# Transformer block: differential attention, retention, gated projections, MLP and final norm

A Trainium2 kernel in raw Bass, and a series of changes to it. Each change is traced through the code, then its result is given.

The sync queue streams weight tiles into two raw slots, and GpSimd splits each into a high and a low float32r part. The Tensor engine forms each product from three matmuls over these parts into PSUM banks that are used in turns; the Scalar engine takes the high part out of a bank, the Vector engine the low part. Loops run over the attention heads, over four retention heads with eight token tiles each, and over the MLP blocks. Every order between engines comes from semaphores, and the class Tally computes most thresholds in the loops as the turn number times the counts per turn plus the local count. In each retention turn the Vector engine copies one row of the table decay into dec, which both the Scalar and Vector engines read as scales, and a wait on o_free closes the turn.

## The inputs

The reference program's inputs, by name, type and shape:

~~~text
x: float32 [1, 1024, 1024]
meta_tokens: float32 [16, 1024]
norm_mix_g: float32 [1, 1024]
w_in: float32 [1, 1024, 11264]
da_lambda_q1: float32 [1, 64]
da_lambda_k1: float32 [1, 64]
da_lambda_q2: float32 [1, 64]
da_lambda_k2: float32 [1, 64]
da_head_g: float32 [1, 128]
w_proj_da: float32 [1, 1024, 1024]
w_proj_ret: float32 [1, 2048, 1024]
w_out: float32 [1, 1024, 1024]
norm_mlp_g: float32 [1, 1024]
w_up: float32 [1, 1024, 4096]
w_down: float32 [1, 4096, 1024]
final_norm_g: float32 [1024]
~~~

## The kernel

This version passes the check below. Parts that the changes do not touch are left out, as marked.

~~~python
import math
from contextlib import ExitStack, contextmanager
import numpy as np
import concourse.bass as bass
from concourse import mybir
F32 = mybir.dt.float32
F32R = mybir.dt.float32r
I32 = mybir.dt.int32
ALU = mybir.AluOpType
ACT = mybir.ActivationFunctionType
AX_X = mybir.AxisListType.X
P = 128
D = 1024
KT = D // P
META = 16
SEQ = 1024
L = META + SEQ
TT = SEQ // P
PAD = P - META
LP = PAD + L
BANK = 512
HALF = SEQ // 2
EPS = 1e-6
DA_HEADS = 8
DH = 64
LAM_INIT = 0.8 - 0.6 * math.exp(-0.3 * 0)
DA_SCALE = DH ** -0.5
RET_HEADS = 4
RDK = D // RET_HEADS
RDV = 2 * D // RET_HEADS
DKT = RDK // P
DVT = RDV // P
FF = 4 * D
FF_BLOCK = 4
N_BLOCKS = FF // P // FF_BLOCK
KV_PARTS = [(0, META + 3 * P), (META + 3 * P, META + 6 * P), (META + 6 * P, L)]
KV_TILES = [(0, 4), (4, 7), (7, 9)]
Q_PARTS = [(META, META + HALF), (META + HALF, L)]
T_DA = 3 * DA_HEADS
T_RET = 12 * RET_HEADS
T_RPROJ = 4 * RET_HEADS
T_RING = T_DA + T_RET + T_RPROJ + KT + 2 * KT + KT
T_ALL = T_RING + N_BLOCKS * 2 * FF_BLOCK
class Tally:
    def __init__(self):
        self.n, self.turn, self.per = 0, None, 0
    def next(self, k=1):
        self.n += k
        return self.value()
    def value(self, back=0):
        v = self.n - back
        assert v > 0
        return v if self.turn is None else self.turn * self.per + v
    def value16(self):
        v = 16 * self.n
        assert v > 0
        return v if self.turn is None else self.turn * (16 * self.per) + v
class Tallies:
    def __init__(self):
        self.of = {}
    def __getitem__(self, name):
        return self.of.setdefault(name, Tally())
    @contextmanager
    def loop(self, eng, turns, per):
        before = {}
        with eng.Fori(0, turns) as turn:
            for name in per:
                t = self[name]
                before[name] = t.n
                t.turn, t.per = turn, per[name]
            frozen = {k: t.n for k, t in self.of.items() if k not in per}
            yield turn
            for k, t in self.of.items():
                if k in before:
                    assert t.n - before[k] in (0, per[k]), (k, t.n - before[k], per[k])
                else:
                    assert t.n == frozen.get(k, 0), (k, t.n - frozen.get(k, 0), "missing")
        for name in per:
            t = self[name]
            t.turn = None
            t.n = before[name] + per[name] * turns
CONST_IN = 16 * 5
DA_TURN = {
    "w_split": 6, "w_used": 6, "proj_full": 16, "proj_hi": 10, "proj_free0": 8, "proj_free1": 8,
    "tr_full": 38, "tr_hi": 34, "tr_free0": 19, "tr_free1": 19, "sc_full": 56, "sc_free": 56,
    "nb": 16, "expd": 32, "a_ready": 16, "pv_full": 16, "pv_low": 16, "pv_free": 16,
    "y_ready": 4, "y_out0": 2, "y_out1": 2, "dve": 114,
}
RET_TURN = {
    "w_split": 12, "w_used": 12, "proj_full": 30, "proj_hi": 10, "proj_free0": 15, "proj_free1": 15,
    "tr_full": 20, "tr_hi": 12, "tr_free0": 10, "tr_free1": 10, "sk_full": 9, "k_hi": 8,
    "k_ready": 8, "st_full": 8, "st_free": 8, "s_hi": 8, "s_ready": 8, "p_mul": 8, "p_hi": 8,
    "p_ready": 8, "o_full": 8, "o_sq": 8, "o_free": 8, "g_sig": 8, "ry_out0": 4, "ry_out1": 4,
    "g_out0": 4, "g_out1": 4, "dve": 96, "dec": 1,
}
MLP_TURN = {
    "w_split": 8, "w_used": 8, "proj_full": 24, "proj_free0": 12, "proj_free1": 12,
    "f_sq": 8, "f_hi": 8, "f_lo": 8,
}
def key_pieces(i):
    n = META + P * (i + 1)
    return [(k, min(k + BANK, n)) for k in range(0, n, BANK)]
def block_groups(i):
    return [(k, min(k + 4, i + 2)) for k in range(0, i + 2, 4)]
def build(nc, t):
    ctx = ExitStack()
    with ctx:
        def sem(name):
            return ctx.enter_context(nc.semaphore(name))
        base = ctx.enter_context(nc.sbuf_tensor("map", [P, 53000], F32))
        origin = 16512
        def at(name, offset, shape, dtype=F32):
            size = int(np.prod(shape))
            assert offset + size <= 53000, (name, offset + size)
            return nc.alloc_sbuf_tensor_at(name, [P, *shape], dtype, offset=origin + 4 * offset)
        class Area:
            def __init__(self, start):
                self.at = start
            def take(self, name, shape, dtype=F32):
                here = self.at
                self.at += (int(np.prod(shape)) + 7) // 8 * 8
                return at(name, here, shape, dtype)
        keep = Area(0)
        ident = keep.take("ident", [P])
        ident_r = keep.take("ident_r", [P], F32R)
        vecs = keep.take("vecs", [2 * KT + 1])
        lamv = keep.take("lamv", [4, DH])
        small = keep.take("small", [96])
        decay = keep.take("decay", [RET_HEADS, P + 3])
        dec = keep.take("dec", [P + 3])
        raw = keep.take("raw", [2, D])
        w_hi = keep.take("w_hi", [2, D], F32R)
        w_lo = keep.take("w_lo", [2, D], F32R)
        u_at = keep.at
        u_hi = keep.take("u_hi", [KT, L], F32R)
        u_lo = keep.take("u_lo", [KT, L], F32R)
        work = keep.at
        ss = small[:, 0:9]
        rs = small[:, 9:18]
# ... lines 140 to 217 left out
        psum = ctx.enter_context(nc.psum_tensor("psum", [P, 8, BANK], F32))
        PROJ, TR, SC, PV = 0, 2, 4, 6
        SK, ST, OUT = 4, 5, 7
        class Named(dict):
            def __missing__(self, name):
                self[name] = sem(name)
                return self[name]
        S = Named()
        block = ctx.enter_context(nc.Block())
        @block.sync
        def _(sp):
            for i in range(2):
                sp.dma_start(raw[:, i, :], t["w"][i]).then_inc(S[f"raw_in{i}"], 16)
            with sp.Fori(1, T_ALL // 2) as pair:
                for i in range(2):
                    sp.wait_ge(S["w_split"], pair * 2 + i - 1)
                    sp.dma_start(raw[:, i, :], t["w"][pair * 2 + i]).then_inc(S[f"raw_in{i}"], 16)
        @block.gpsimd
        def _(pool):
            def split(slot, landed, n, hi, lo, apart=True):
                pool.wait_ge(S[f"raw_in{slot}"], landed)
                if apart:
                    pool.nop(nofuse=True)
                nc.gpsimd.tensor_copy(hi, raw[:, slot, :]).then_inc(S["w_hi"], 1)
                pool.wait_ge(S["w_hi"], n)
                nc.gpsimd.tensor_tensor(lo, raw[:, slot, :], hi.bitcast(F32), ALU.subtract)\
                    .then_inc(S["w_split"], 1)
            for i in range(2):
                split(i, 16, i + 1, w_hi[:, i, :], w_lo[:, i, :], apart=False)
            with pool.Fori(1, T_RING // 2) as pair:
                for i in range(2):
                    pool.wait_ge(S["w_used"], pair * 2 + i - 1)
                    split(i, pair * 16 + 16, pair * 2 + i + 1, w_hi[:, i, :], w_lo[:, i, :])
            def mlp_block(b, first):
                n0 = T_RING + (0 if first else 8 * b)
                for j in range(8):
                    if j < 4:
                        back = 2 if (first or j >= 2) else 6
                        hi, lo = w_hi[:, j % 2, :], w_lo[:, j % 2, :]
                    else:
                        back = 8
                        hi, lo = wd_hi[:, j - 4, :], wd_lo[:, j - 4, :]
                    if first:
                        pool.wait_ge(S["w_used"], T_RING + j + 1 - back)
                        split(j % 2, 16 * ((T_RING + j) // 2 + 1), T_RING + j + 1, hi, lo,
                              apart=False)
                    else:
                        pool.wait_ge(S["w_used"], b * 8 + (T_RING + j + 1 - back))
                        split(j % 2, b * 64 + 16 * ((T_RING + j) // 2 + 1),
                              b * 8 + (T_RING + j + 1), hi, lo)
            mlp_block(0, True)
            with pool.Fori(1, N_BLOCKS) as b:
                mlp_block(b, False)
        @block.tensor
        def _(pe):
            seen = Tallies()
            turn = [0, 0, 0]
            def product(out, st_hi, st_lo, mv_hi, mv_lo, first, last):
                nc.tensor.matmul(out, st_hi, mv_hi, start=first, stop=False)
                nc.tensor.matmul(out, st_hi, mv_lo, start=False, stop=False)
                return nc.tensor.matmul(out, st_lo, mv_hi, start=False, stop=last)
            def next_weights():
                pe.wait_ge(S["w_split"], seen["w_split"].next())
            def take_proj():
# ... lines 282 to 284 left out
                if free.n:
                    pe.wait_ge(S[f"proj_free{b}"], free.value())
                free.next()
                return PROJ + b
# ... lines 289 to 312 left out
            def all_free(name):
                for b in range(2):
                    pe.wait_ge(S[f"{name}{b}"], seen[f"{name}{b}"].value())
# ... lines 316 to 332 left out
            all_free("tr_free")
            pe.wait_ge(S["pads"], 2)
            tile = [0]
            def da_group(g):
                if g in (0, 3, 6):
                    next_weights()
                    tile[0] += 1
                first = 1 if g in (0, 3, 6) and tile[0] > 1 else 0
                part = KV_PARTS[g % 3] if g < 6 else Q_PARTS[g - 6]
                project((tile[0] - 1) % 2, u_hi, u_lo, part, first)
            def da_values(part):
                last = (turn[0] - 2) % 2
                pe.wait_ge(S[f"proj_free{last}"], seen[f"proj_free{last}"].value())
                b = take_tr()
                for j, tok in enumerate(range(*KV_TILES[part])):
# ... lines 348 to 375 left out
            def da_turn_y():
                pe.wait_ge(S["y_ready"], seen["y_ready"].next())
                b = take_tr()
                for j in range(4):
                    mm = nc.tensor.transpose(psum[:, b, j * P:(j + 1) * P], y_q[:, j, :], ident[:, :])
                mm.then_inc(S["tr_full"], 1)
            def da_values_sum(s):
# ... lines 383 to 394 left out
                mm.then_inc(S["pv_full"], 1)
            def da_step(s, prev=True, more=True):
                i = s % TT
                da_scores(s)
# ... lines 399 to 422 left out
            def ret_values(m, part):
                last = (turn[0] - 2) % 2
                pe.wait_ge(S[f"proj_free{last}"], seen[f"proj_free{last}"].value())
                b = take_tr()
                for j, tok in enumerate(range(*KV_TILES[part])):
# ... lines 428 to 430 left out
            def ret_turn_y(c):
                pe.wait_ge(S["o_free"], seen["o_free"].value())
                b = take_tr()
                for j in range(DVT):
                    mm = nc.tensor.transpose(psum[:, b, j * P:(j + 1) * P],
                                             o_n[:, c % 2, j * P:(j + 1) * P], ident[:, :])
                mm.then_inc(S["tr_full"], 1)
# ... lines 438 to 452 left out
            def ret_state(c):
                pe.wait_ge(S["k_ready"], seen["k_ready"].next())
                if seen["st_free"].n:
                    pe.wait_ge(S["st_free"], seen["st_free"].value())
                seen["st_free"].next()
                for d in range(DKT):
                    cols = slice(d * P, (d + 1) * P)
                    mm = product(psum[:, ST + d, :], kt_hi[:, cols], kt_lo[:, cols],
                                 rv_hi[:, c + 1, :], rv_lo[:, c + 1, :], True, True)
                mm.then_inc(S["st_full"], 1)
            def ret_out(c):
                q = slice(c * P, (c + 1) * P)
                if seen["o_free"].n:
                    pe.wait_ge(S["o_free"], seen["o_free"].value())
                seen["o_free"].next()
                pe.wait_ge(S["s_ready"], seen["s_ready"].next())
# ... lines 469 to 472 left out
                product(psum[:, OUT, :], p_hi[:, :], p_lo[:, :], rv_hi[:, c + 1, :],
                        rv_lo[:, c + 1, :], False, True).then_inc(S["o_full"], 1)
            pe.wait_ge(S["pads"], 3)
            with seen.loop(pe, RET_HEADS, RET_TURN):
                late = []
# ... lines 478 to 503 left out
                    def middle(c=c):
                        ret_out(c)
                        if c < TT - 1:
                            ret_state(c)
# ... lines 508 to 511 left out
            def operand_ready(n):
                pe.wait_ge(S["y_split"], seen["y_split"].next(n))
# ... lines 514 to 535 left out
            HALVES = [(0, HALF), (HALF, SEQ)]
# ... lines 537 to 549 left out
            def turn_o(g):
                last = (turn[0] - 1 - g) % 2
                b = take_tr()
                for j in range(4):
                    mm = nc.tensor.transpose(psum[:, b, j * P:(j + 1) * P],
                                             o_st[:, last, j * P:(j + 1) * P], ident[:, :])
                mm.then_inc(S["tr_full"], 1)
            def out_group(m, half, late=True):
                project(m % 2, y_hi, y_lo, HALVES[half], 1 - half)
                if late:
                    b = turn[0] % 2
                    pe.wait_ge(S[f"proj_free{b}"], seen[f"proj_free{b}"].value())
                    turn_o(1)
            next_weights()
# ... lines 564 to 584 left out
            def mlp(first):
# ... lines 586 to 592 left out
                for tok in range(TT):
                    for half in range(2):
# ... lines 595 to 606 left out
                        mm.then_inc(S["proj_full"], 1)
            mlp(True)
            with seen.loop(pe, N_BLOCKS - 1, MLP_TURN):
                mlp(False)
        @block.scalar
        def _(act):
            seen = Tallies()
            turn = [0, 0]
            def wait(name, k=1):
                act.wait_ge(S[name], seen[name].next(k))
            def bank_proj():
                b = turn[0] % 2
                turn[0] += 1
                seen["proj_full"].next()
                seen[f"proj_free{b}"].next()
                return PROJ + b
            def bank_tr():
                b = turn[1] % 2
                turn[1] += 1
                seen["tr_full"].next()
                seen[f"tr_free{b}"].next()
                return TR + b
            def filled(name):
                act.wait_ge(S[name], seen[name].value())
            def free(b):
                return S[f"proj_free{b}" if b < TR else f"tr_free{b - TR}"]
            def step(ins):
                ins.then_inc(S["act"], 1)
                seen["act"].next()
            def settle():
                act.wait_ge(S["act"], seen["act"].value())
# ... lines 638 to 640 left out
            for dst, src in ((ident[:, :], t["ident"]), (bias[:, :], t["dist"]), (vecs[:, :], t["vecs"]),
                             (lamv[:, :, :], t["lamv"]), (decay[:, :, :], t["decay"])):
                act.dma_start(dst, src).then_inc(S["const_in"], 16)
            act.dma_start(x_meta[0:META, :], t["meta"]).then_inc(S["x_a"], 16)
            for j in range(TT):
                act.dma_start(x_in[:, j, :], t["x"][j * P:(j + 1) * P, :])\
                    .then_inc(S["x_a" if j < 4 else "x_b"], 16)
            act.wait_ge(S["pads"], 1)
            act.wait_ge(S["const_in"], CONST_IN)
            act.wait_ge(S["x_a"], 5 * 16)
# ... lines 651 to 661 left out
            def norm_turned(g0, dst, c0, groups):
                for m in groups:
                    b = bank_tr()
                    filled("tr_full")
                    nc.scalar.activation(dst[:, m, c0:c0 + BANK], psum[:, b, :], ACT.Copy,
                                         scale=vecs[:, g0 + m:g0 + m + 1]).then_inc(S["tr_hi"], 1)
            norm_turned(0, u_hi, META, range(KT))
            b = bank_tr()
# ... lines 670 to 687 left out
            def da_values(part, p):
                b = bank_tr()
                filled("tr_full")
                t0, t1 = KV_TILES[part]
                nc.scalar.activation(v_da[:, p, t0:t1, 0, :],
                                     psum[:, b, 0:(t1 - t0) * P].rearrange("p (t n) -> p t n", n=P),
                                     ACT.Copy).then_inc(S["tr_hi"], 1)
            def da_turned(s):
                for g0, g1 in block_groups(s % TT):
                    b = bank_tr()
                    filled("tr_full")
                    nc.scalar.activation(at_hi[:, g0:g1, :],
                                         psum[:, b, 0:(g1 - g0) * P].rearrange("p (t n) -> p t n", n=P),
                                         ACT.Copy).then_inc(S["tr_hi"], 1)
            stores = [0]
            def da_y(head, half):
                b = bank_tr()
                filled("tr_full")
# ... lines 706 to 716 left out
            def da_exp(s):
                wait("nb")
                nk = META + P * (s % TT + 1)
                for c in range(2):
                    zc = z[:, s % 2, c, PAD:PAD + nk]
                    nc.scalar.activation(zc, zc, ACT.Exp, bias=nb[:, c:c + 1], scale=DA_SCALE,
                                         accum_out=sums[:, s % 2, c:c + 1]).then_inc(S["expd"], 1)
            def da_low(s):
                wait("pv_full")
                nc.scalar.activation(y_low[:, s % 2, :], psum[:, PV + s % 2, P:2 * P], ACT.Copy,
                                     scale=rec[:, s % 2, 0:1]).then_inc(S["pv_low"], 1)
            def da_step(s, head, prev=True, more=True):
                i = s % TT
                if prev:
# ... lines 731 to 756 left out
            def ret_values(m, part):
                b = bank_tr()
                filled("tr_full")
                t0, t1 = KV_TILES[part]
                nc.scalar.activation(rv_hi[:, t0:t1, m * P:(m + 1) * P],
                                     psum[:, b, 0:(t1 - t0) * P].rearrange("p (t n) -> p t n", n=P),
                                     ACT.Copy).then_inc(S["tr_hi"], 1)
            def ret_hi(dst):
                b = bank_proj()
                filled("proj_full")
                nc.scalar.activation(dst, psum[:, b, 0:dst.shape[-1]], ACT.Copy)\
                    .then_inc(S["proj_hi"], 1)
            def ret_keys(head):
                nc.scalar.activation(kt_hi[:, :], psum[:, SK, P:P + RDK], ACT.Copy,
                                     scale=dec[:, P + 1:P + 2]).then_inc(S["k_hi"], 1)
            def ret_state():
                wait("st_free")
                nc.scalar.activation(s_hi[:, :, :], state[:, :, :], ACT.Copy).then_inc(S["s_hi"], 1)
            def ret_y(head, c):
                b = bank_tr()
                filled("tr_full")
                slot = c % 2
                out = seen[f"ry_out{slot}"]
                act.wait_ge(S[f"ry_out{slot}"], out.value16())
# ... lines 781 to 788 left out
            with seen.loop(act, RET_HEADS, RET_TURN) as head:
# ... lines 790 to 801 left out
                    for part in range(3):
                        c0, c1 = KV_PARTS[part]
                        ret_hi(rk_hi[:, d, PAD + c0:PAD + c1])
                        for m1, p1 in late:
                            ret_values(m1, p1)
                        late = []
                for d in range(DKT):
                    for part in range(2):
                        ret_hi(rq_hi[:, d, part * HALF:(part + 1) * HALF])
                wait("dec")
                wait("sk_full")
                ret_keys(head)
                ret_state()
                for c in range(TT):
                    wait("p_mul")
                    seen["sk_full"].next()
                    nc.scalar.activation(p_hi[:, :], p_f[:, :], ACT.Copy).then_inc(S["p_hi"], 1)
                    if c < TT - 1:
                        ret_keys(head)
                    wait("o_full")
                    nc.scalar.activation(junk3[:, :], psum[:, OUT, :], ACT.Square,
                                         scale=dec[:, P:P + 1],
                                         accum_out=ss[:, c % 2:c % 2 + 1]).then_inc(S["o_sq"], 1)
                    if c < TT - 1:
                        ret_state()
                    b = bank_proj()
                    filled("proj_full")
                    nc.scalar.activation(sg[:, :], psum[:, b, :], ACT.Sigmoid).then_inc(S["g_sig"], 1)
                    act.wait_ge(free(b), seen[f"proj_free{b}"].value())
                    m, half = c // 2, c % 2
                    act.dma_start(t["gr"][head, :, m, half * HALF:(half + 1) * HALF], g_st[:, c % 2, :])\
                        .then_inc(S[f"g_out{c % 2}"], 16)
                    seen[f"g_out{c % 2}"].next()
                    if c:
                        ret_y(head, c - 1)
                ret_y(head, TT - 1)
            for slot in range(2):
                act.wait_ge(S[f"ry_out{slot}"], seen[f"ry_out{slot}"].value16())
                act.wait_ge(S[f"g_out{slot}"], seen[f"g_out{slot}"].value16())
            tiles = [0]
            def load(n):
                slot = n % 2
                if n >= 2:
                    act.wait_ge(S["y_split"], n - 1)
                act.dma_start(y_in[:, slot, :], t["yr"][n // 4, :, n % 4, :]).then_inc(S[f"y_in{slot}"], 16)
                act.dma_start(g_in[:, slot, :], t["gr"][n // 4, :, n % 4, :]).then_inc(S[f"y_in{slot}"], 16)
            def load_da(n):
                k = n - 16
                act.wait_ge(S["y_split"], n - 1)
                act.dma_start(y_in[:, n % 2, :], t["yd"][k]).then_inc(S[f"y_in{n % 2}"], 16)
# ... lines 852 to 868 left out
            def gate_half(half):
                b = bank_proj()
                filled("proj_full")
                if seen["gated"].n > 1:
                    act.wait_ge(S["gated"], seen["gated"].value(1))
                seen["gated"].next()
                nc.scalar.activation(gate[:, half, :], psum[:, b, :], ACT.Sigmoid).then_inc(free(b), 1)
# ... lines 876 to 928 left out
            def store_out(j):
                act.wait_ge(S["fin"], j + 1)
                act.dma_start(t["out"][0, j * P:(j + 1) * P, :], out_st[:, j % 2, :])\
                    .then_inc(S[f"out{j % 2}"], 16)
            for j in range(TT):
                for b in range(2):
                    act.wait_ge(S[f"proj_free{b}"], seen[f"proj_free{b}"].value(TT - 1 - j))
                if j:
                    settle()
# ... lines 938 to 945 left out
        def _(dve):
# ... lines 947 to 950 left out
            def wait(name, k=1):
                dve.wait_ge(S[name], seen[name].next(k))
            def bank_proj():
                b = turn[0] % 2
                turn[0] += 1
                seen["proj_full"].next()
                seen[f"proj_free{b}"].next()
                return PROJ + b
            def bank_tr():
                b = turn[1] % 2
                turn[1] += 1
                seen["tr_full"].next()
                seen[f"tr_free{b}"].next()
                return TR + b
            def filled(name):
                dve.wait_ge(S[name], seen[name].value())
            def free(b):
                return S[f"proj_free{b}" if b < TR else f"tr_free{b - TR}"]
            def link(ins):
                ins.then_inc(S["dve"], 1)
                dve.wait_ge(S["dve"], seen["dve"].next())
            def rsqrt(c0, c1, n):
                x, y, w = ms[:, c0:c1], rs[:, c0:c1], nt[:, c0:c1]
                link(nc.vector.tensor_scalar(x, ss[:, c0:c1], 1.0 / n, EPS, ALU.mult, ALU.add))
                link(nc.vector.tensor_scalar(w.bitcast(I32), x.bitcast(I32), 1, None,
                                             ALU.logical_shift_right))
                link(nc.vector.tensor_scalar(y.bitcast(I32), w.bitcast(I32), -1.0, float(0x5F3759DF),
                                             ALU.mult, ALU.add))
                for _ in range(3):
                    link(nc.vector.tensor_tensor(w, y, y, ALU.mult))
                    link(nc.vector.scalar_tensor_tensor(w, w, -0.5, x, ALU.mult, ALU.mult))
                    link(nc.vector.scalar_tensor_tensor(y, w, 1.5, y, ALU.add, ALU.mult))
            def low(dst, b, hi, n):
                src = psum[:, b, 0:n]
                if len(dst.shape) == 3:
                    src = src.rearrange("p (t n) -> p t n", n=P)
                return nc.vector.tensor_tensor(dst, src, hi.bitcast(F32), ALU.subtract)
            nc.vector.memset(small[:, :], 0.0).then_inc(S["pads"], 1)
            dve.wait_ge(S["pads"], 1)
            dve.wait_ge(S["const_in"], CONST_IN)
            nc.vector.tensor_copy(ident_r[:, :], ident[:, :])
# ... lines 992 to 999 left out
            for part in range(2):
# ... lines 1001 to 1008 left out
                last.then_inc(S["diag"], 1)
            def norm_turned(g0, hi, lo, c0):
                for m in range(KT):
                    b = bank_tr()
                    wait("tr_hi")
                    nc.vector.scalar_tensor_tensor(lo[:, m, c0:c0 + BANK], psum[:, b, :],
                                                   vecs[:, g0 + m:g0 + m + 1],
                                                   hi[:, m, c0:c0 + BANK].bitcast(F32),
                                                   ALU.mult, ALU.subtract).then_inc(free(b), 1)
            norm_turned(0, u_hi, u_lo, META)
            b = bank_tr()
# ... lines 1020 to 1026 left out
            for par in range(2):
                nc.vector.memset(z[:, par, 0, 0:PAD], 0.0)
            nc.vector.memset(vt[:, 0:PAD], 0.0).then_inc(S["pads"], 1)
            def da_group(g, p):
                b = bank_proj()
# ... lines 1032 to 1035 left out
                hi, lo = (k_hi, k_lo) if g < 6 else (q_hi, q_lo)
                low(lo[:, p, c0:c1], b, hi[:, p, c0:c1], c1 - c0).then_inc(free(b), 1)
            def da_values(part, p):
                b = bank_tr()
                wait("tr_hi")
                t0, t1 = KV_TILES[part]
                low(v_da[:, p, t0:t1, 1, :], b, v_da[:, p, t0:t1, 0, :], (t1 - t0) * P)\
                    .then_inc(free(b), 1)
            def da_logits(s):
                i = s % TT
                if i == 0:
                    link(nc.vector.tensor_scalar(bias[:, :], bias[:, :], 0.5, None, ALU.mult))
                pieces = key_pieces(i)
                for c in range(2):
                    for j, (k0, k1) in enumerate(pieces):
                        b = SC + turn[2] % 2
                        turn[2] += 1
                        wait("sc_full")
                        off = k0 + P * (TT - 1 - i)
                        dve.nop(nofuse=True)
                        nc.vector.tensor_tensor_reduce(z[:, s % 2, c, PAD + k0:PAD + k1], psum[:, b, 0:k1 - k0],
                                                       bias[:, off:off + k1 - k0], 1.0, -3e38,
                                                       ALU.add, ALU.max, mx[:, c, j:j + 1])\
                            .then_inc(S["sc_free"], 1)
                        seen["sc_free"].next()
                dve.wait_ge(S["sc_free"], seen["sc_free"].value())
                link(nc.vector.tensor_reduce(mxc[:, :], mx[:, :, 0:len(pieces)], AX_X, ALU.max))
                nc.vector.tensor_scalar(nb[:, :], mxc[:, :], -DA_SCALE, None, ALU.mult).then_inc(S["nb"], 1)
                seen["nb"].next()
            def da_turned(s):
                for g0, g1 in block_groups(s % TT):
                    b = bank_tr()
                    wait("tr_hi")
                    low(at_lo[:, g0:g1, :], b, at_hi[:, g0:g1, :], (g1 - g0) * P).then_inc(free(b), 1)
            def da_combine(s):
# ... lines 1071 to 1076 left out
                z0, z1 = z[:, par, 0, PAD:PAD + nk], z[:, par, 1, PAD:PAD + nk]
                nc.vector.scalar_tensor_tensor(z0, z1, cf, z0, ALU.mult, ALU.add).then_inc(S["a_ready"], 1)
            def da_y(s):
                j = s % 4
# ... lines 1081 to 1088 left out
                if j == 3:
# ... lines 1090 to 1093 left out
                    last.then_inc(S["y_ready"], 1)
            def da_step(s, prev=True, more=True):
                i = s % TT
                da_logits(s)
# ... lines 1098 to 1124 left out
            for x in (rk_hi, rk_lo):
                for d in range(DKT):
                    nc.vector.memset(x[:, d, 0:PAD].bitcast(F32), 0.0)
            nc.vector.memset(rvt[:, 0:PAD], 0.0).then_inc(S["pads"], 1)
            def ret_values(m, part):
                b = bank_tr()
                wait("tr_hi")
                t0, t1 = KV_TILES[part]
                cols = slice(m * P, (m + 1) * P)
                low(rv_lo[:, t0:t1, cols], b, rv_hi[:, t0:t1, cols], (t1 - t0) * P).then_inc(free(b), 1)
            def ret_low(hi, lo):
                b = bank_proj()
                wait("proj_hi")
                low(lo, b, hi, lo.shape[-1]).then_inc(free(b), 1)
            def ret_keys(head):
                wait("k_hi")
                nc.vector.scalar_tensor_tensor(kt_lo[:, :], psum[:, SK, P:P + RDK], dec[:, P + 1:P + 2],
                                               kt_hi[:, :].bitcast(F32), ALU.mult, ALU.subtract)\
                    .then_inc(S["k_ready"], 1)
            def ret_state(head, first):
                wait("st_full")
                flat = state[:, :, :].rearrange("p d n -> p (d n)")
                src = psum[:, ST:ST + DKT, :].rearrange("p d n -> p (d n)")
                if first:
                    ins = nc.vector.tensor_copy(flat, src)
                else:
                    ins = nc.vector.scalar_tensor_tensor(flat, flat, dec[:, P + 2:P + 3], src,
                                                         ALU.mult, ALU.add)
                seen["st_free"].next()
                ins.then_inc(S["st_free"], 1)
                wait("s_hi")
                nc.vector.tensor_tensor(s_lo[:, :, :], state[:, :, :], s_hi[:, :, :].bitcast(F32),
                                        ALU.subtract).then_inc(S["s_ready"], 1)
            with seen.loop(dve, RET_HEADS, RET_TURN) as head:
                nc.vector.tensor_copy(dec[:, :], decay[:, head, :]).then_inc(S["dec"], 1)
                seen["dec"].next()
                dve.wait_ge(S["dec"], seen["dec"].value())
                late = []
                for m in range(DVT):
                    for part in range(3):
                        bank_proj()
                        for m1, p1 in late:
                            ret_values(m1, p1)
                        late = [(m, part)]
                for d in range(DKT):
                    for part in range(3):
# ... lines 1171 to 1175 left out
                for d in range(DKT):
                    for part in range(2):
                        cols = slice(part * HALF, (part + 1) * HALF)
                        ret_low(rq_hi[:, d, cols], rq_lo[:, d, cols])
                seen["sk_full"].next()
                ret_keys(head)
                ret_state(head, True)
                for c in range(TT):
                    wait("sk_full")
                    nc.vector.tensor_tensor(p_f[:, :], psum[:, SK, 0:P], dec[:, 0:P], ALU.mult)\
                        .then_inc(S["p_mul"], 1)
                    wait("p_hi")
                    nc.vector.tensor_tensor(p_lo[:, :], p_f[:, :], p_hi[:, :].bitcast(F32), ALU.subtract)\
                        .then_inc(S["p_ready"], 1)
                    if c < TT - 1:
                        ret_keys(head)
                    wait("o_sq")
                    rsqrt(c % 2, c % 2 + 1, RDV)
                    nc.vector.tensor_scalar(o_n[:, c % 2, :], psum[:, OUT, :], dec[:, P:P + 1],
                                            rs[:, c % 2:c % 2 + 1], ALU.mult, ALU.mult)\
                        .then_inc(S["o_free"], 1)
                    if c < TT - 1:
                        ret_state(head, False)
                    b = bank_proj()
                    wait("g_sig")
                    out = seen[f"g_out{c % 2}"]
                    dve.wait_ge(S[f"g_out{c % 2}"], out.value16())
                    out.next()
                    nc.vector.tensor_tensor(g_st[:, c % 2, :], psum[:, b, :], sg[:, :], ALU.mult)\
                        .then_inc(free(b), 1)
                    bank_tr()
                dve.wait_ge(S["o_free"], seen["o_free"].next(TT))
            for slot in range(2):
                dve.wait_ge(S[f"ry_out{slot}"], 16 * (1 + 4 * RET_HEADS))
                dve.wait_ge(S[f"g_out{slot}"], seen[f"g_out{slot}"].value16())
            def split_ret(n):
                slot = n % 2
                dve.wait_ge(S[f"y_in{slot}"], 32 * (n // 2 + 1))
                nc.vector.tensor_tensor(y_in[:, slot, :], y_in[:, slot, :], g_in[:, slot, :], ALU.mult)\
                    .then_inc(S["y_mul"], 1)
                split_low(n)
            def split_low(n):
                wait("y_hi")
                nc.vector.tensor_tensor(y_lo[:, n % 8, :], y_in[:, n % 2, :], y_hi[:, n % 8, :].bitcast(F32),
                                        ALU.subtract).then_inc(S["y_split"], 1)
            def ret_add(hr, g):
# ... lines 1222 to 1227 left out
                else:
                    dve.wait_ge(free(b), seen[f"proj_free{b}"].value(1))
                    nc.vector.tensor_tensor(a, a, psum[:, b, :], ALU.add).then_inc(free(b), 1)
            for n in range(4):
# ... lines 1232 to 1238 left out
            def gate_wait(b):
                dve.wait_ge(free(b), seen[f"proj_free{b}"].value())
            for m in range(KT):
                for half in range(2):
                    b = bank_proj()
                    gate_wait(b)
                    a = acc[:, m, half * HALF:(half + 1) * HALF]
                    nc.vector.tensor_tensor(a, a, gate[:, half, :], ALU.mult).then_inc(S["gated"], 1)
                    seen["gated"].next()
                split_low(16 + m)
            for m in range(KT):
# ... lines 1250 to 1252 left out
                for half in range(2):
# ... lines 1254 to 1257 left out
                    sem_b = free(b)
                    nc.vector.tensor_tensor(g, psum[:, b, :], g, ALU.mult).then_inc(sem_b, 1)
                    dve.wait_ge(sem_b, seen[f"proj_free{b}"].value())
                    dve.wait_ge(S["gated"], seen["gated"].value())
                    nc.vector.tensor_tensor(a, a, g, ALU.add).then_inc(S["gated"], 1)
# ... lines 1263 to 1284 left out
            def mlp():
                for g in range(2 * FF_BLOCK):
                    b = bank_proj()
                    dve.wait_ge(free(b), seen[f"proj_free{b}"].value())
                    nc.vector.tensor_tensor(f_s[:, b, :], f_r[:, b, :], f_r[:, b, :], ALU.mult)\
                        .then_inc(S["f_sq"], 1)
# ... lines 1291 to 1297 left out
                for tok in range(TT):
                    for half in range(2):
                        b = bank_proj()
                        filled("proj_full")
                        dve.wait_ge(free(b), seen[f"proj_free{b}"].value(1))
                        h = h2[:, tok, half * BANK:(half + 1) * BANK]
                        nc.vector.tensor_tensor(h, h, psum[:, b, :], ALU.add).then_inc(free(b), 1)
# ... lines 1305 to 1308 left out
            for j in range(TT):
# ... lines 1310 to 1313 left out
                nc.vector.scalar_tensor_tensor(out_st[:, j % 2, :], h2[:, j, :], rs[:, j:j + 1],
                                               g_fin[:, :], ALU.mult, ALU.mult).then_inc(S["fin"], 1)
def feature_tiles(w):
    k, m = w.shape
    return w.reshape(k // P, P, m // P, P).transpose(2, 1, 0, 3).reshape(m // P, P, k)
def weight_stream(w_in, w_da, w_ret, w_out, w_up, w_down):
# ... lines 1320 to 1332 left out
    mlp = np.stack([up.reshape(N_BLOCKS, FF_BLOCK, P, D), down.reshape(N_BLOCKS, FF_BLOCK, P, D)], axis=1)
    return np.concatenate([tiles[np.array(order)], ret, gate_r, both, feature_tiles(w_out),
                           mlp.reshape(-1, P, D)])
def decay_tables():
    j, i = np.arange(P, dtype=np.float64)[:, None], np.arange(P, dtype=np.float64)[None, :]
    out = np.zeros((P, RET_HEADS, P + 3))
    for h in range(RET_HEADS):
        g = 1.0 - 2.0 ** (-5.0 - h)
        out[:, h, 0:P] = np.where(i >= j, g ** -(j + 1.0), 0.0) * RDK ** -0.5
        out[:, h, P] = g ** (j[:, 0] + 1.0)
        out[:, h, P + 1] = g ** (P - 1.0 - j[:, 0]) * RDK ** -0.5
        out[:, h, P + 2] = g ** P
    return out.astype(np.float32)
def distance_table():
    q, k = np.arange(P)[:, None] + META + SEQ - P, np.arange(L)[None, :]
    return np.where(k <= q, (k - q) / DA_SCALE, -1e30).astype(np.float32)
def kernel(x, meta_tokens, norm_mix_g, w_in, da_lambda_q1, da_lambda_k1, da_lambda_q2, da_lambda_k2,
           da_head_g, w_proj_da, w_proj_ret, w_out, norm_mlp_g, w_up, w_down, final_norm_g):
    import concourse.bacc as bacc
    from concourse.bass_utils import run_bass_kernel_spmd
    np_in = {
        "x": np.asarray(x)[0],
        "meta": np.asarray(meta_tokens),
        "w": weight_stream(np.asarray(w_in)[0], np.asarray(w_proj_da)[0], np.asarray(w_proj_ret)[0],
                           np.asarray(w_out)[0], np.asarray(w_up)[0], np.asarray(w_down)[0]),
        "vecs": np.concatenate([np.asarray(norm_mix_g)[0].reshape(KT, P),
                                np.asarray(norm_mlp_g)[0].reshape(KT, P),
                                np.asarray(da_head_g)[0].reshape(1, P)]).T,
        "lamv": np.broadcast_to(np.stack([np.asarray(v)[0] for v in (
            da_lambda_q1, da_lambda_k1, da_lambda_q2, da_lambda_k2)])[None], (P, 4, DH)),
        "g_fin": np.broadcast_to(np.asarray(final_norm_g)[None], (P, D)),
        "ident": np.eye(P, dtype=np.float32),
        "dist": distance_table(),
        "decay": decay_tables(),
    }
    nc = bacc.Bacc("TRN2", target_bir_lowering=False, num_devices=1)
    arrays, t = {}, {}
    for name, a in np_in.items():
        a = np.ascontiguousarray(a)
        arrays[f"in_{name}"] = a
        t[name] = nc.dram_tensor(f"in_{name}", a.shape, mybir.dt.from_np(a.dtype), kind="ExternalInput").ap()
    t["out"] = nc.dram_tensor("out_0", (1, SEQ, D), F32, kind="ExternalOutput").ap()
    t["yd"] = nc.dram_tensor("y_da_scratch", (DA_HEADS, P, SEQ), F32, kind="Internal").ap()
    t["yr"] = nc.dram_tensor("y_ret_scratch", (RET_HEADS, P, DVT, SEQ), F32, kind="Internal").ap()
    t["gr"] = nc.dram_tensor("gate_scratch", (RET_HEADS, P, DVT, SEQ), F32, kind="Internal").ap()
    build(nc, t)
    r = run_bass_kernel_spmd(nc, [arrays], core_ids=[0])
    return r.results[0]["out_0"]
~~~

## The check

Each version is built for the chip and then run in the instruction-level simulator with its race detector on. The run must end, and the outputs must be finite and agree with the reference within bounds. A version can fail by a data race (a PSUM bank conflict among them), a semaphore race, a deadlock, NaN or inf, wrong values, a read of memory that it has not written, or a refusal by the build. The simulator fills memory that was never written with NaN and refuses most reads of bytes that still belong to an earlier tile.

## Change 1, to the kernel above

~~~diff
--- before.py
+++ after.py
@@ -1138,7 +1138,7 @@
                 low(lo, b, hi, lo.shape[-1]).then_inc(free(b), 1)
             def ret_keys(head):
                 wait("k_hi")
-                nc.vector.scalar_tensor_tensor(kt_lo[:, :], psum[:, SK, P:P + RDK], dec[:, P + 1:P + 2],
+                nc.vector.scalar_tensor_tensor(kt_lo[:, :], psum[:, SK, P:P + RDK], decay[:, head, P + 1:P + 2],
                                                kt_hi[:, :].bitcast(F32), ALU.mult, ALU.subtract)\
                     .then_inc(S["k_ready"], 1)
             def ret_state(head, first):
@@ -1148,7 +1148,7 @@
                 if first:
                     ins = nc.vector.tensor_copy(flat, src)
                 else:
-                    ins = nc.vector.scalar_tensor_tensor(flat, flat, dec[:, P + 2:P + 3], src,
+                    ins = nc.vector.scalar_tensor_tensor(flat, flat, decay[:, head, P + 2:P + 3], src,
                                                          ALU.mult, ALU.add)
                 seen["st_free"].next()
                 ins.then_inc(S["st_free"], 1)
~~~

The Vector engine's ret_keys and ret_state take their per-partition decay scalars from decay[:, head, ...] instead of from the per-head copy dec. Two things are to be checked: whether a scalar operand of scalar_tensor_tensor may sit at an address that depends on the loop value head, and whether decay still holds the loaded table for every head when these instructions read it.

`head` is the value of the Vector engine's own Fori, and `nc.vector.tensor_copy(dec[:, :], decay[:, head, :])` already takes an input whose start moves with it. `decay[:, head, P + 1:P + 2]` is a [P, 1] fp32 operand at element head * 131 + 129 of a 524-element row; head 3 with `P + 2` gives element 523, the last one. The Trainium skill's page on DVE scalar operands describes a pointer scalar as one [P, 1] value per partition. `head` changes only the start address, always by whole 4-byte elements, and the start partition stays 0, so the operand is legal.

The Scalar queue loads decay as one of five DMAs that each add 16 to `const_in`, and the Vector engine waits for `CONST_IN`, 80, so all five have landed in full. decay has its own floats in keep, below `work = keep.at`. The tensor_copy that stays reads row 3 after three whole passes of the same body, so the table outlives a turn. Each scalar has the bits that dec holds.

Verdict: it passes the check.

Result: the version passed the check.

## Change 2, to the kernel above

~~~diff
--- before.py
+++ after.py
@@ -1182,7 +1182,7 @@
                 ret_state(head, True)
                 for c in range(TT):
                     wait("sk_full")
-                    nc.vector.tensor_tensor(p_f[:, :], psum[:, SK, 0:P], dec[:, 0:P], ALU.mult)\
+                    nc.vector.tensor_tensor(p_f[:, :], psum[:, SK, 0:P], decay[:, head, 0:P], ALU.mult)\
                         .then_inc(S["p_mul"], 1)
                     wait("p_hi")
                     nc.vector.tensor_tensor(p_lo[:, :], p_f[:, :], p_hi[:, :].bitcast(F32), ALU.subtract)\
@@ -1191,7 +1191,7 @@
                         ret_keys(head)
                     wait("o_sq")
                     rsqrt(c % 2, c % 2 + 1, RDV)
-                    nc.vector.tensor_scalar(o_n[:, c % 2, :], psum[:, OUT, :], dec[:, P:P + 1],
+                    nc.vector.tensor_scalar(o_n[:, c % 2, :], psum[:, OUT, :], decay[:, head, P:P + 1],
                                             rs[:, c % 2:c % 2 + 1], ALU.mult, ALU.mult)\
                         .then_inc(S["o_free"], 1)
                     if c < TT - 1:
@@ -1204,7 +1204,6 @@
                     nc.vector.tensor_tensor(g_st[:, c % 2, :], psum[:, b, :], sg[:, :], ALU.mult)\
                         .then_inc(free(b), 1)
                     bank_tr()
-                dve.wait_ge(S["o_free"], seen["o_free"].next(TT))
             for slot in range(2):
                 dve.wait_ge(S[f"ry_out{slot}"], 16 * (1 + 4 * RET_HEADS))
                 dve.wait_ge(S[f"g_out{slot}"], seen[f"g_out{slot}"].value16())
~~~

The Vector engine's p_f and o_n instructions read decay[:, head, ...] instead of dec, and the wait on o_free that closes each head's turn is removed. Two things are to be checked: whether every remaining read of dec is known to have finished before the next turn's tensor_copy overwrites it, and whether the Tallies accounting of o_free stays consistent without that next(TT).

dec is still read by ret_keys on both engines, by the Vector engine's ret_state and by the Square. The last `kt_lo` of a turn, at c = 6, raises `k_ready`; the Tensor engine's ret_state waits for it before the matmuls that raise `st_full`, and the Vector engine waits for `st_full`. The ret_state instruction behind that wait raises `st_free`; the Scalar engine waits for it before the activation that raises `s_hi`, and the Vector engine waits for `s_hi` in the same call. The Scalar engine's own reads raise `k_hi` and `o_sq`, which the Vector engine also waits for, the last at c = 7. The next turn's tensor_copy stands behind all these waits, so every read has ended.

`o_free` is in RET_TURN with 8, so `loop` records it in `before`. Its check accepts a difference of 0 or 8, and the Vector engine's difference is now 0. On exit n rises by 8 * 4 = 32, the number of o_n increments. The Tensor engine counts o_free in a Tallies object of its own. The accounting holds.

Verdict: it passes the check.

Result: the version passed the check.

## Change 3, to the kernel above

~~~diff
--- before.py
+++ after.py
@@ -237,7 +237,7 @@
             def split(slot, landed, n, hi, lo, apart=True):
                 pool.wait_ge(S[f"raw_in{slot}"], landed)
                 if apart:
-                    pool.nop(nofuse=True)
+                    pool.wait_ge(S["w_hi"], 1)
                 nc.gpsimd.tensor_copy(hi, raw[:, slot, :]).then_inc(S["w_hi"], 1)
                 pool.wait_ge(S["w_hi"], n)
                 nc.gpsimd.tensor_tensor(lo, raw[:, slot, :], hi.bitcast(F32), ALU.subtract)\
@@ -618,7 +618,6 @@
                 b = turn[0] % 2
                 turn[0] += 1
                 seen["proj_full"].next()
-                seen[f"proj_free{b}"].next()
                 return PROJ + b
             def bank_tr():
                 b = turn[1] % 2
@@ -1052,7 +1051,7 @@
                         turn[2] += 1
                         wait("sc_full")
                         off = k0 + P * (TT - 1 - i)
-                        dve.nop(nofuse=True)
+                        dve.wait_ge(S["pads"], 2)
                         nc.vector.tensor_tensor_reduce(z[:, s % 2, c, PAD + k0:PAD + k1], psum[:, b, 0:k1 - k0],
                                                        bias[:, off:off + k1 - k0], 1.0, -3e38,
                                                        ALU.add, ALU.max, mx[:, c, j:j + 1])\
@@ -1204,7 +1203,6 @@
                     nc.vector.tensor_tensor(g_st[:, c % 2, :], psum[:, b, :], sg[:, :], ALU.mult)\
                         .then_inc(free(b), 1)
                     bank_tr()
-                dve.wait_ge(S["o_free"], seen["o_free"].next(TT))
             for slot in range(2):
                 dve.wait_ge(S[f"ry_out{slot}"], 16 * (1 + 4 * RET_HEADS))
                 dve.wait_ge(S[f"g_out{slot}"], seen[f"g_out{slot}"].value16())
~~~

Two nops become waits on w_hi and pads, the Scalar engine's bank_proj stops counting proj_free0 and proj_free1, and the Vector engine's closing o_free wait goes. Two things are to be checked: whether the last o_n read of dec is ordered before the next turn's tensor_copy into dec, and whether the Scalar engine's later waits on proj_free0 and proj_free1 still get valid thresholds.

At c = 7 o_n still reads `dec[:, P:P + 1]`. Behind it stand waits on `g_sig` and `g_out1`, the `g_st` multiply and the next turn's tensor_copy into dec; the Vector engine no longer waits for the `o_free` that reports o_n. That overwrite is unordered, but it needs head 1.

RET_TURN gives 30 projection groups per turn, the 8 gates last, so 22 groups, 11 per bank, precede gate c = 0. The store of `g_st[:, c % 2, :]` waits for `seen[f"proj_free{b}"].value()`, and the release that reports the multiply into g_st is, at c = 0, the bank's twelfth of the turn. bank_proj no longer advances the tally; `loop` accepts a difference of 0, and value() asks for no release of this turn. The Tensor engine refills a bank only after its previous release, so the wait is already met when the gate's `proj_full` arrives.

The DMA is then issued right behind the Sigmoid whose `g_sig` the Vector engine's multiply still awaits. At head 0, c = 0, it reads g_st before its first write, ahead of the dec overwrite.

Verdict: it reads memory that it has not written, or goes out of bounds.

Result: the version read memory that it had not written, or went out of bounds.

~~~text
RuntimeError: Attempt to read data for sbuf tensor g_st_99 (id: 57) accessed memory that's uninitialized
~~~

## Change 4, to the kernel above

~~~diff
--- before.py
+++ after.py
@@ -808,7 +808,6 @@
                 for d in range(DKT):
                     for part in range(2):
                         ret_hi(rq_hi[:, d, part * HALF:(part + 1) * HALF])
-                wait("dec")
                 wait("sk_full")
                 ret_keys(head)
                 ret_state()
@@ -820,7 +819,7 @@
                         ret_keys(head)
                     wait("o_full")
                     nc.scalar.activation(junk3[:, :], psum[:, OUT, :], ACT.Square,
-                                         scale=dec[:, P:P + 1],
+                                         scale=decay[:, head, P:P + 1],
                                          accum_out=ss[:, c % 2:c % 2 + 1]).then_inc(S["o_sq"], 1)
                     if c < TT - 1:
                         ret_state()
~~~

The Scalar engine no longer waits on the dec semaphore, and its Square activation takes its scale from decay[:, head, P:P + 1]. Two things are to be checked: whether the Scalar engine's ret_keys, which still reads dec, is ordered after this turn's tensor_copy into dec by other semaphores, and whether the Square may take a scale whose address depends on head.

The Vector engine writes dec at the top of a turn and passes `dve.wait_ge(S["dec"], seen["dec"].value())` before its other work. Its ret_low then raises `proj_free` for each rq group. The four rq groups alternate between two banks, so the fourth reuses the bank of the second, and `pe.wait_ge(S[f"proj_free{b}"], free.value())` holds the Tensor engine until ret_low has released it. The Scalar engine's last ret_hi waits for the fourth group's `proj_full`, and ret_keys comes behind it. Copy, dec wait, ret_low, `proj_free`, `proj_full`, ret_keys: the read of dec is ordered in every turn. The Scalar engine's tally of dec now moves by 0, which `loop` accepts.

The Square's scale is a [P, 1] fp32 operand at element head * 131 + 128, at most 521 of 524. The Trainium skill's ScalarE page allows a scale as a per-partition pointer operand, and `head` is this engine's own Fori value. `act.wait_ge(S["const_in"], CONST_IN)` asks for 80, five full DMAs of 16, so decay has landed, and its column P has the bits copied into dec.

Verdict: it passes the check.

Result: the version passed the check.

## Change 5, on top of change 2

~~~diff
--- before.py
+++ after.py
@@ -1182,7 +1182,7 @@
                 ret_state(head, True)
                 for c in range(TT):
                     wait("sk_full")
-                    nc.vector.tensor_tensor(p_f[:, :], psum[:, SK, 0:P], decay[:, head, 0:P], ALU.mult)\
+                    nc.vector.tensor_tensor(p_f[:, :], psum[:, SK, 0:P], dec[:, 0:P], ALU.mult)\
                         .then_inc(S["p_mul"], 1)
                     wait("p_hi")
                     nc.vector.tensor_tensor(p_lo[:, :], p_f[:, :], p_hi[:, :].bitcast(F32), ALU.subtract)\
~~~

The p_f multiply reads dec[:, 0:P] again, while o_n keeps reading decay[:, head, P:P + 1] and the closing o_free wait stays absent. Two things are to be checked: whether the last p_f read of dec has finished before the next turn's tensor_copy writes dec, and whether the reads of dec in ret_keys, ret_state and the Square activation have finished by then too.

At c = 7 the p_f multiply reads `dec[:, 0:P]` and raises `p_mul`, the eighth of the turn. The Scalar engine takes that count in `wait("p_mul")` before it writes `p_hi[:, :]` and raises `p_hi`, and the Vector engine takes `p_hi` before p_lo. The next tensor_copy into dec is issued only behind that wait, so the multiply has finished reading.

The Scalar engine's eighth ret_keys raises the eighth `k_hi`, which the Vector engine's ret_keys at c = 6 waits for. The `kt_lo` instruction there reads dec and raises `k_ready`; the Tensor engine needs the eighth `k_ready` for the eighth `st_full`, and the Vector engine's ret_state waits for it. That ret_state reads `dec[:, P + 2:P + 3]` and raises `st_free`, which the Scalar engine awaits before `s_hi`; the Vector engine then waits for `s_hi`. The Square at c = 7 raises `o_sq`, awaited before rsqrt. o_n, the one instruction behind these waits that needs a decay scalar, takes it from `decay[:, head, P:P + 1]`. Each read of dec ends before the copy.

Verdict: it passes the check.

Result: the version passed the check.
